# A change to a kernel

A Trainium2 kernel in Tile. Each change is traced through the code before it is run; then its result is given, and at the end why.

## The inputs

From the reference program:

~~~python
D_MODEL = 1024
BATCH = 1
SEQ = 512
DEPTH = 2
N_EVEN = (DEPTH + 1) // 2
N_ODD = DEPTH // 2
NSA_HEADS = 8
HEAD_DIM = 64
KV_GROUPS = 2
HEADS_PER_GROUP = NSA_HEADS // KV_GROUPS
N_BRANCH = 3
CMP_BLOCK = 32
CMP_STRIDE = 16
CMP_HIDDEN = 128
SEL_BLOCK = 64
SEL_TOPK = 8
WINDOW = 512
Q_BLOCK = 128
FORCE_BONUS = 1e4
NEG = -1e30
POOL_WIDTH = D_MODEL // 2
POOL_WINDOWS = (2, 4, 8, 16)
POOL_GROUPS = len(POOL_WINDOWS)
POOL_GROUP_DIM = POOL_WIDTH // POOL_GROUPS
NSA_WIDTH = NSA_HEADS * HEAD_DIM
KV_WIDTH = KV_GROUPS * HEAD_DIM
GATE_WIDTH = NSA_HEADS * N_BRANCH
IN_WIDTH = NSA_WIDTH + N_BRANCH * 2 * KV_WIDTH + GATE_WIDTH + POOL_WIDTH
MIX_WIDTH = NSA_WIDTH + POOL_WIDTH
CONV_WIDTH = 31
FFN_HIDDEN = -(-8 * D_MODEL // (3 * 256)) * 256
kernel_name = "hybrid_nsa_pool_conformer_swiglu"
_drawn_inputs = setup_inputs
def setup_inputs(seed: int = 0) -> dict:
    key = jax.random.key(seed)
    keys = iter(jax.random.split(key, 32))
    def nrm(shape, scale):
        return jax.random.normal(next(keys), shape, jnp.float32) * scale
    def gain(shape):
        return 1.0 + nrm(shape, 0.05)
    dh = HEAD_DIM
    return {
        "x": nrm((BATCH, SEQ, D_MODEL), 1.0),
        "mix_norm": gain((DEPTH, D_MODEL)),
        "ffn_norm": gain((DEPTH, D_MODEL)),
        "nsa_w_in": nrm((N_EVEN, D_MODEL, IN_WIDTH), D_MODEL ** -0.5),
        "cmp_pos_k": nrm((N_EVEN, CMP_BLOCK, dh), 0.1),
        "cmp_pos_v": nrm((N_EVEN, CMP_BLOCK, dh), 0.1),
        "cmp_k_w1": nrm((N_EVEN, CMP_BLOCK * dh, CMP_HIDDEN), (CMP_BLOCK * dh) ** -0.5),
        "cmp_k_w2": nrm((N_EVEN, CMP_HIDDEN, dh), CMP_HIDDEN ** -0.5),
        "cmp_v_w1": nrm((N_EVEN, CMP_BLOCK * dh, CMP_HIDDEN), (CMP_BLOCK * dh) ** -0.5),
        "cmp_v_w2": nrm((N_EVEN, CMP_HIDDEN, dh), CMP_HIDDEN ** -0.5),
        "pool_w": nrm((N_EVEN, POOL_GROUPS, POOL_GROUP_DIM, POOL_GROUP_DIM), POOL_GROUP_DIM ** -0.5),
        "pool_scale": gain((N_EVEN, POOL_WIDTH)),
        "mix_w_out": nrm((N_EVEN, MIX_WIDTH, D_MODEL), MIX_WIDTH ** -0.5),
        "conv_w_pw1": nrm((N_ODD, D_MODEL, 2 * D_MODEL), D_MODEL ** -0.5),
        "conv_b_pw1": nrm((N_ODD, 2 * D_MODEL), 0.02),
        "conv_w_dw": nrm((N_ODD, CONV_WIDTH, D_MODEL), CONV_WIDTH ** -0.5),
        "conv_b_dw": nrm((N_ODD, D_MODEL), 0.02),
        "conv_ln_g": gain((N_ODD, D_MODEL)),
        "conv_ln_b": nrm((N_ODD, D_MODEL), 0.02),
        "conv_w_pw2": nrm((N_ODD, D_MODEL, D_MODEL), D_MODEL ** -0.5),
        "conv_b_pw2": nrm((N_ODD, D_MODEL), 0.02),
        "ffn_w_gate": nrm((DEPTH, D_MODEL, FFN_HIDDEN), D_MODEL ** -0.5),
        "ffn_w_up": nrm((DEPTH, D_MODEL, FFN_HIDDEN), D_MODEL ** -0.5),
        "ffn_w_down": nrm((DEPTH, FFN_HIDDEN, D_MODEL), FFN_HIDDEN ** -0.5),
        "final_norm": gain((D_MODEL,)),
    }
def setup_inputs(seed=0):
    import zlib
    import numpy as np
    out = dict(_drawn_inputs(seed))
    spreads = {}
    factors = {'cmp_pos_k': 25.488,
     'conv_b_pw1': 5.523,
     'conv_b_dw': 3.191,
     'conv_ln_b': 6.6,
     'conv_b_pw2': 4.08}
    for name, (base, spread) in spreads.items():
        noise = np.random.default_rng([zlib.crc32(name.encode()), seed]).standard_normal(out[name].shape)
        drawn = base * np.exp(spread * noise) if base else spread * noise
        out[name] = __import__('jax').numpy.asarray(drawn.astype(out[name].dtype))
    for name, factor in factors.items():
        out[name] = (out[name] * factor).astype(out[name].dtype)
    return out
~~~

## The kernel

This version passes the check below. Parts that the changes do not touch are left out, as marked.

~~~python
from contextlib import ExitStack
import numpy as np
import concourse.bass as bass
from concourse import mybir
F32 = mybir.dt.float32
F32R = mybir.dt.float32r
AF = mybir.ActivationFunctionType
ALU = mybir.AluOpType
PSUM = bass.MemoryType.PSUM
P = 128
T = 512
D = 1024
KT = D // P
TB = T // P
NH = 8
DH = 64
# ... lines 17 to 21 left out
UW = D
POOLW = (2, 4, 8, 16)
ALL = slice(0, T)
# ... lines 25 to 29 left out
C_ATT = 388
# ... lines 31 to 35 left out
C_Q = 1088
# ... lines 37 to 39 left out
V_MN = 0
V_FN = 16
# ... lines 42 to 48 left out
V_BP2 = 332
V_PK = 340
V_PV = 356
NVEC = 372
PH = 4
NTZ = 37 * PH
VT = 5
PRB = 8
SLACK = 1.0
TZLAG = 1
# ... lines 59 to 64 stand in the diff
PREP2 = 17
WB = 3
VERB = True
LOG = []
BANKS = {"A": 2, "B": 3, "C": 2, "D": 1}
LAG = 2
def body(tc, I, out, dbg=None):
    nc = tc.nc
    dbg = dbg or {}
    pins = [False]
    wrote, used, rings = {}, {}, {}
    def tile_of(ap):
        n = ap.tensor.name
        return n if n[:2] != "cp" else f"{n}.{ap.offset}"
    def ready(ap):
        return wrote.get(tile_of(ap), (0.0,))[0]
    class Engine:
# ... lines 82 to 84 left out
        def __getattr__(self, name):
            def emit(*args, **kw):
# ... lines 87 to 92 left out
                waits = [wrote.get(tile_of(a)) for a in aps[parts:]]
                if not parts:
                    waits.append(used.get(tile_of(out)))
                start = max([self.t] + [w[0] + 0.06 for w in waits if w and w[1] is not self])
# ... lines 97 to 108 left out
        def __init__(self, pool, key=None):
            self.pool, self.key = pool, key
        def tile(self, shape, dtype, name, tag=None, bufs=1):
            t = self.pool.tile(shape, dtype, name=name, tag=tag or name, bufs=bufs)
            ring = rings.setdefault((id(self), tag or name), [])
            ring.append(tile_of(t))
            if len(ring) > bufs:
                used[tile_of(t)] = used.get(ring[-1 - bufs])
            return t
    def cols(ap):
        n = 1
        for d in ap.shape[1:]:
            n *= d
        return n
    V = Engine(nc.vector, lambda o, aps, n=0: 0.1 + (n or cols(o)) / 960)
    S = Engine(nc.scalar, lambda o, aps, n=0: (0.11 if len(aps) < 3 else 0.2) + (n or cols(o)) / 1220)
    G = Engine(nc.gpsimd, lambda o, aps, n=0: 0.15 + (n or cols(o)) / 476 + 0.5 * ((n or cols(o)) <= 4))
    V.chain = G.chain = 0.12
    E = Engine(nc.tensor, lambda o, aps, n=0: 0 if n else max(128, cols(o)) * (4 if aps[-1].dtype == F32 else 1) / 2400)
    class Task:
        def __init__(self, engines, end=None, when=None):
            self.engines = engines if isinstance(engines, tuple) else (engines,)
            self.time, self.when, self.begun = end, when, end is not None
        @property
        def end(self):
            return self.when() if self.when else self.time
        @end.setter
        def end(self, v):
            self.time, self.begun = v, True
    queue = []
    DBG = [0]
    slots = {}
# ... lines 141 to 146 left out
    def put(engines, fn, deps=(), prio=0.0, after=(), n=T):
        t = Task(engines)
        t.fn, t.deps, t.prio, t.after, t.steps = fn, deps, prio, after, None
        t.cost = {e: e.cost(None, [], n) for e in t.engines}
        queue.append(t)
        return t
    def slot(tag, bufs):
        ring = slots.setdefault(tag, [])
        free = ring[-bufs] if len(ring) >= bufs else []
        prev = ring[-1][:1] if ring else []
        ring.append([])
        return ring[-1], free, prev
    def plan_run(goal=None):
        while queue and not (goal and all(t.end is not None for t in goal)):
# ... lines 161 to 167 left out
            for e in (E, V, S, G):
                c = None
                for r, t in ready_at:
# ... lines 171 to 173 left out
                    if len(t.engines) > 1:
                        def over(o):
                            wait = sum(u.cost[o] for q, u in ready_at if u is not t and u.engines == (o,) and u.prio < t.prio and q <= o.t + 0.5)
# ... lines 177 to 179 left out
                    key = (max(start, e.t + 0.05), t.prio)
# ... lines 181 to 200 left out
                if what():
                    break
            else:
                idle = [e for e in (V, S) if e.fill]
                if DBG[0] > 3000 and 1:
                    print("STUCK", [(e.t, bool(e.fill)) for e in (E,V,S,G)], slots.keys())
                    for t in queue[:12]: print(t.fn, [e.eng for e in t.engines][:1], t.prio, [d.end for d in flat(t.deps)], [d.end for d in flat(t.after)], getattr(t.fn,'__defaults__',None))
                    raise RuntimeError("no step is ready")
# ... lines 209 to 214 stand in the diff
        return len(units) - 1
    w_in, w_vg = I["w_in"], I["w_vg"]
    u_kc, u_vc = unit(w_in[4]), unit(w_in[5])
    u_q = [unit(w_in[0])]
    u_ks = unit(w_in[6])
    u_c1 = [unit(I["w_c1"][j]) for j in range(4)]
    u_c2 = unit(I["w_c2"])
    u_vg = [unit(w_vg[:, 0:840]), unit(w_vg[:, 840:1680]), unit(w_vg[:, 1680:2240])]
    u_kw = unit(w_in[7])
# ... lines 224 to 234 left out
    u_p1 = [(unit(I["w_p1"][i]), unit(I["w_p1"][KT + i])) for i in range(KT)]
    u_p2 = [[unit(I["w_p2"][j]) for j in range(KT)] for _ in range(2)]
    u_f1 = [(gu_units(1, c), dn_units(1, c)) for c in range(len(FCH))]
    u_last = dn_units(1, len(FCH) - 1)
    with tc.tile_pool(name="cn", bufs=1) as cn, tc.tile_pool(name="wp", bufs=1) as wp, \
            tc.tile_pool(name="xp", bufs=1) as xp, tc.tile_pool(name="ps", bufs=1, space=PSUM) as pp:
        cn, wp, xp, pp = (Timed(v) for v in (cn, wp, xp, pp))
        con = cn.tile([P, C_ATT], F32, name="con")
        vec = cn.tile([P, NVEC], F32, name="vec")
# ... lines 244 to 257 stand in the diff
            while st["high"] < min(n, len(units)):
                i = st["high"]
                load_to(i + 1)
                cols = units[i].shape[1]
                h = wp.tile([P, UW], F32R, name=f"wh{i}", tag="wh", bufs=WB)
                S.activation(h[:, :cols], raws[i][:, :cols], AF.Copy)
                highs[i] = h
                st["high"] += 1
        def low_to(n, e=V):
            while st["low"] < min(n, len(units)):
                i = st["low"]
                high_to(i + 1)
                cols = units[i].shape[1]
                lo = wp.tile([P, UW], F32R, name=f"wl{i}", tag="wl", bufs=WB)
                r, h = raws.pop(i), highs.pop(i)
                e.tensor_tensor(lo[:, :cols], r[:, :cols], h[:, :cols].bitcast(F32), op=ALU.subtract)
                split_units[i] = (h, lo)
                st["low"] += 1
        def get(i, ahead=3):
            low_to(max(i + 1, i + ahead - 1))
# ... lines 278 to 294 stand in the diff
        def mm3(ps, wh, wl, ah, al, first, last):
            E.matmul(ps, wh, ah, start=first, stop=False)
            E.matmul(ps, wh, al, start=False, stop=False)
            E.matmul(ps, wl, ah, start=False, stop=last)
        def linear(ps, w, hs, n=KT, off=0, first=True, last=True):
            wh, wl = w
            for k in range(n):
                c = slice((off + k) * P, (off + k + 1) * P)
                mm3(ps, wh[:, c], wl[:, c], hs[k][0], hs[k][1], first and k == 0, last and k == n - 1)
        def hilo(src, name, pool, tag, bufs, cols=T, g=None):
            h = pool.tile([P, cols], F32R, name=name + "h", tag=tag + "h", bufs=bufs)
            lo = pool.tile([P, cols], F32R, name=name + "l", tag=tag + "l", bufs=bufs)
            split(src, h, lo, g)
            return h, lo
        def split(src, h, lo, g=None):
# ... lines 310 to 315 left out
        def inv_sqrt(acc, eps, tag, bc, seg=ALL, sp=None, bank="D", keep=None):
            n = seg.stop - seg.start
            nb = n // P
            if sp is None:
                sp = psum(bank, "st" + tag, 8)
# ... lines 321 to 336 left out
        class Norm:
            def __init__(self, tag, gcol=None, pool=xp):
                self.tag, self.gcol = tag, gcol
                self.bc = xp.tile([P, T], F32, name="bc" + tag, tag="bc", bufs=1)
                self.acc = xp.tile([P, T], F32, name="acc" + tag, tag="acc", bufs=1)
                if gcol is not None:
                    self.hs = [tuple(pool.tile([P, T], F32R, name=f"xs{tag}{j}{p}", tag="xs" + p, bufs=KT) for p in "hl")
                               for j in range(KT)]
                self.sq, self.r = {}, []
            def add(self, j, seg=ALL):
                self.scalar(j, seg)
                self.vector(j, seg)
# ... lines 349 to 354 left out
                    self.sq[j] = xp.tile([P, T], F32, name=f"sq{self.tag}{seg.start}{j}", tag="sq", bufs=2)
                    S.activation(self.sq[j][:, seg], x[j][:, seg], AF.Square)
            def vector(self, j, seg=ALL):
                if self.gcol is not None:
                    h, lo = (v[:, seg] for v in self.hs[j])
# ... lines 360 to 363 left out
            def stages(self, seg=ALL, bank="D"):
                return inv_sqrt(self.acc, 1e-6, f"{self.tag}{seg.start}", self.bc, seg, bank=bank, keep=self.r)
        def gate_up(l, c, fp, us, nm, hid, seg=ALL, after=None, norm=None):
            n = seg.stop - seg.start
            hs = [tuple(v[:, seg] for v in h) for h in nm.hs]
            bc = nm.bc[:, seg]
            after = after or (lambda: None)
            late = []
            for i in range(FCH[c]):
# ... lines 373 to 375 left out
                h, lo = (v[:, seg] for v in hid[i])
# ... lines 377 to 382 left out
                def gate():
# ... lines 384 to 397 left out
                V.tensor_tensor(a, u_ps, a, op=ALU.mult)
                S.activation(h, a, AF.Copy)
                late.append(lambda a=a, h=h, lo=lo: V.tensor_tensor(lo, a, h.bitcast(F32), op=ALU.subtract))
                if i == FCH[c] - 1:
                    late.pop()()
        def down(l, c, us, hid, seg=ALL, after=None):
            hs = [tuple(v[:, seg] for v in h) for h in hid]
            for j in range(KT):
                d_ps = psum("C", f"d{l}{c}{j}{seg.start}", seg.stop - seg.start)
                linear(d_ps, get(us[j]), hs, n=FCH[c])
# ... lines 408 to 413 stand in the diff
        def dump(name, ap):
# ... lines 415 to 439 stand in the diff
                S.activation(h, c2, AF.Copy)
                V.tensor_tensor(lo, c2, h.bitcast(F32), op=ALU.subtract)
                pab = psum("C", "pab")
                for u in range(4):
                    wh, wl = get(u_c1[u])
                    half = u // 2
                    o = pab[:, half * 256:half * 256 + 256]
                    for i in range(4):
                        a = (u % 2) * 4 + i
                        s0 = 2 * half
                        rh, rl = (v[:, a, s0:s0 + 64].rearrange("p s k -> p (s k)") for v in (h, lo))
                        mm3(o, rh, rl, wh[:, 256 * i:256 * i + 256], wl[:, 256 * i:256 * i + 256], a == 0, a == 7)
                hn = cm.tile([P, T], F32, name="hn")
                S.activation(hn, pab, AF.Copy)
                hp = psum("C", "hp", P)
                for kv in range(2):
                    for half in range(2):
                        E.matmul(hp[:, DH * kv:DH * kv + DH], hn[:, half * 256 + P * kv:half * 256 + P * kv + P],
                                         att[:, C_SEL + P * kv + DH * half:C_SEL + P * kv + DH * half + DH], start=half == 0, stop=half == 1)
# ... lines 459 to 465 stand in the diff
                    linear(ps, w, hs[2 * c:2 * c + 2], n=2, off=2 * c, first=c == 0, last=c == 3)
                    yield
# ... lines 468 to 500 stand in the diff
            gkl = cm.tile([P, 64], F32R, name="gkl")
            gek2 = ge[:, 0]
            S.activation(gkh, gek2, AF.Copy)
            V.tensor_tensor(gkl, gek2, gkh.bitcast(F32), op=ALU.subtract)
            kps = psum("C", "kcmp", 64)
            mm3(kps, c2h[:, 0:P], c2l[:, 0:P], gkh, gkl, True, True)
            kch = at.tile([P, 64], F32R, name="kch")
            kcl = at.tile([P, 64], F32R, name="kcl")
            S.activation(kch, kps, AF.Copy)
            V.tensor_tensor(kcl, kps, kch.bitcast(F32), op=ALU.subtract)
# ... lines 511 to 527 left out
            vh = [at.tile([P, 5, P], F32R, name=f"vh{b}") for b in range(TB)]
            vl = [at.tile([P, 5, P], F32R, name=f"vl{b}") for b in range(TB)]
            for b in range(TB):
                for v in (vh[b], vl[b]):
                    G.memset(v.bitcast(F32)[:, :, 0:DH], 0.0)
            gate = at.tile([P, TB, 24], F32, name="gate")
            vw = [get(u_vg[0], 3), get(u_vg[1], 2), get(u_vg[2], 1)]
            for b in range(TB):
                ps = psum("A", f"v{b}", 280)
                ts = slice(b * P, (b + 1) * P)
                for k in range(KT):
                    wh, wl = vw[k // 3]
                    c = slice((k % 3) * 280, (k % 3 + 1) * 280)
                    E.matmul(ps, hs[k][0][:, ts], wh[:, c], start=k == 0, stop=False)
# ... lines 542 to 554 stand in the diff
            cms.close()
            ips = ExitStack()
            ap = Timed(ips.enter_context(tc.tile_pool(name="ap", bufs=1)))
            o_ps, ct = {}, {}
            def cmp_probs(pr):
                g = pr // 2
                sp = psum("C", f"cs{pr}", 256)
                for b in range(TB):
# ... lines 563 to 573 left out
                m = ap.tile([P, TB, 2], F32, name=f"cm{pr}", tag="cm", bufs=2)
# ... lines 575 to 599 left out
            CHUNKS = ((0,), (1, 3), (2,))
            items = [(pr, s, br) for pr in range(4) for s in range(2) for br in (1, 2)]
            probs, parts = {}, {}
            def scores(n, b):
                pr, s, br = items[n]
# ... lines 605 to 716 left out
            for j in range(KT):
                ps = psum("A", f"op{j}")
                linear(ps, get(u_out[j]), mixed)
                V.tensor_tensor(x[j], ps, x[j], op=ALU.add)
                dump(f"x0_{j}", x[j])
        nm = Norm("f0", V_FN)
        for j in range(KT):
            nm.add(j)
# ... lines 725 to 731 stand in the diff
            return i - VT
        def tap(i, k):
            return vec[:, V_DW + i * CW + k:V_DW + i * CW + k + 1]
        def toeplitz_weights(i, g):
            w = vph[:, NTZ * i0(i) + 36 * g:NTZ * i0(i) + 36 * g + 36].rearrange("p (d a) -> p d a", a=PH)
            G.tensor_tensor(tz[i0(i)][:, g], base.to_broadcast([P, 9, PH, 32]), w.unsqueeze(3).to_broadcast([P, 9, PH, 32]), op=ALU.mult)
        with tc.tile_pool(name="f0", bufs=1) as fp:
            fp = Timed(fp)
            for c in range(len(FCH)):
# ... lines 741 to 746 left out
                if c == len(FCH) - 1:
                    nm = Norm("m1", V_MN + KT)
# ... lines 749 to 755 left out
        hs, bc = nm.hs, nm.bc
        cvs = ExitStack()
        cv = Timed(cvs.enter_context(tc.tile_pool(name="cv", bufs=1)))
        H = T // 2
        z = [cv.tile([P, CW - 1 + T], F32, name=f"z{i}") for i in range(VT)]
        zp = [cv.tile([P, PH, 8 + T // PH], F32, name=f"zp{i}") for i in range(VT, KT)]
        zo = [cv.tile([P, T], F32, name=f"zo{i}") for i in range(VT, KT)]
        for v in z:
            G.memset(v[:, 0:CW - 1], 0.0)
# ... lines 765 to 771 stand in the diff
            v = z[i][:, CW - 1:] if i < VT else zo[i - VT]
            return v[:, seg]
        class Conv:
            def __init__(self, i):
                self.i = i
                self.left = list(range(CW))
                self.ps, self.acc = [], None
                self.turn = self.adds = 0
                jobs.append(self)
            def src(self, k):
# ... lines 782 to 791 left out
            def scalar(self):
                k = self.left.pop()
                if self.acc is None:
                    self.acc = cv.tile([P, T], F32, name=f"cl{self.i}", tag="cl", bufs=2)
                    S.activation(self.acc, self.src(k), AF.Identity, scale=tap(self.i, k), bias=vec[:, V_BDW + self.i:V_BDW + self.i + 1])
                    return
                pr = cv.tile([P, T], F32, name=f"pr{self.i}{k}", tag="pr", bufs=PRB)
# ... lines 799 to 801 left out
                def add(e):
                    e.tensor_tensor(self.acc, self.acc, pr, op=ALU.add)
                    self.adds -= 1
                    adds[0] -= 1
# ... lines 806 to 831 left out
        def scalar_step():
            left = sum(len(j.left) for j in jobs)
            if adds[0] >= PRB or max(G.t, S.t) + (adds[0] + 1) * 1.33 > V.t + left * 0.7 + SLACK:
                return False
            for j in jobs:
                if ready(z[j.i]) > S.t + 0.2 or len(j.left) < 1 + (not j.ps) + (j.acc is None):
                    continue
                if j.acc is None and sum(o.acc is not None for o in jobs) >= 2:
                    continue
                j.scalar()
# ... lines 842 to 873 stand in the diff
                norm = nm.stages()
                a = put(E, lambda e: next(norm), [a], -30)
                a = put(V, lambda e: next(norm), [Task(G, None, lambda: ready(nm.r[0]) if nm.r else None)], -30, after=[a])
            g, g_use = product("B", u_p1[i][1], hs, f"pg{i}", prio + 5.6)
            if i == 0:
                a = put(E, lambda e: next(norm, None), [a], -30)
            ta_use, ta_free, ta_prev = slot("ta", 1)
            tg_use, tg_free, tg_prev = slot("tg", 2)
            tile = {}
# ... lines 883 to 889 stand in the diff
            a_use.append(ta)
            g_use.append(tg)
            sg = put(S, lambda e: e.activation(tile["tg"], tile["tg"], AF.Sigmoid, bias=vec[:, V_BP1 + KT + i:V_BP1 + KT + i + 1]), [tg], prio + 8)
            gates.append(sg)
            def gated(e):
                o = z[i][:, CW - 1:] if i < VT else tile["ta"]
                e.scalar_tensor_tensor(o, tile["ta"], vec[:, V_BP1 + i:V_BP1 + i + 1], tile["tg"], op0=ALU.add, op1=ALU.mult)
                if i < VT:
# ... lines 898 to 903 left out
            def shuffle(g):
                def f(e):
                    for q in range(PH):
                        dst = zp[i - VT][32 * q:32 * q + 32, g, 8:]
                        src = tile["ta"][32 * g:32 * g + 32, q:T:PH]
                        if e is S:
                            S.activation(dst, src, AF.Copy)
                        else:
                            V.tensor_copy(dst, src)
                return f
            sh = [put((V, S), shuffle(g), [zt], prio + 9.5, n=4 * P) for g in range(PH)]
            ta_use += sh
            return sh
        def toeplitz(i, zs, prio):
            parts = ((0, 1, 2), (3,))
            t = None
# ... lines 920 to 935 stand in the diff
                                S.activation(dst, src, AF.Identity, bias=bias)
                            else:
                                V.tensor_scalar(dst, src, bias, None, op0=ALU.add)
                        yield
                t = put(E, f, [zs, free], prio, after=[prev, t])
                un = put((V, S), untangle, [t], prio + 8, n=T)
                un.cost = {V: 0.94 * len(groups), S: len(groups)}
                uses.extend((t, un))
# ... lines 944 to 946 left out
            def f(e):
                if hf not in mu:
                    mu[hf] = psum("DA"[hf], f"mu{hf}", H)
                E.matmul(mu[hf], ones, zc(i, HALF[hf]), start=count[hf] == 0, stop=count[hf] == KT - 1)
                count[hf] += 1
            return put(E, f, [done[i], *mu_free[hf]], prio, after=mu_prev[hf])
        def layer_norm(hf, prio, engs):
# ... lines 954 to 958 left out
            ctr, sums, prev = [], [], []
# ... lines 960 to 970 left out
            for i in range(KT):
                q_use, q_free, q_prev = slot("pr", PRB)
                def center(e, i=i):
                    e.scalar_tensor_tensor(zc(i, seg), mu[hf], -1.0 / D, zc(i, seg), op0=ALU.mult, op1=ALU.add)
                def square(e, i=i):
                    sqs[i] = cv.tile([P, T], F32, name=f"lsq{hf}{i}", tag="pr", bufs=PRB)[:, :H]
                    S.activation(sqs[i], zc(i, seg), AF.Square)
                ctr.append(put(V, center, [mean[hf]], prio + 0.1 * i, n=H))
                sq = put(S, square, [ctr[-1], q_free], prio + 0.1 * i, after=q_prev, n=H)
                q_use.append(sq)
                if hf == 0:
                    if i in PAIRS:
# ... lines 983 to 985 left out
                        sq = t
# ... lines 987 to 992 left out
                    def add(e, i=i):
                        e.tensor_tensor(sqs[0], sqs[0], sqs[i], op=ALU.add)
# ... lines 995 to 1012 left out
            for i in range(KT):
# ... lines 1014 to 1019 left out
                def high(e, i=i, zi=zi):
                    if not yx:
                        yx.extend(tuple(xp.tile([P, T], F32R, name=f"ys{k}{p}", tag="xs" + p, bufs=KT) for p in "hl") for k in range(KT))
                    ys[hf, i] = tuple(v[:, seg] for v in yx[i])
                    if e is S:
                        S.activation(ys[hf, i][0], zi, AF.Copy)
                    else:
                        e.tensor_copy(ys[hf, i][0], zi)
                def low(e, i=i, zi=zi):
                    e.tensor_tensor(ys[hf, i][1], zi, ys[hf, i][0].bitcast(F32), op=ALU.subtract)
# ... lines 1030 to 1033 left out
                lo = put((V, G), low, [h], p + 0.5, n=H)
                res.append([h, lo])
            return res
        def rsqrt_tasks(box, sums, eps, name, prio, free=(), prev=(), tag="C"):
# ... lines 1038 to 1040 left out
            def power(e):
                box["r"] = xp.tile([P, TB], F32, name="r" + name, tag="rr", bufs=2)
                G.tensor_tensor(box["r"][:, 0:2], box["v"][:, 0:2], con[:, C_HALF:C_HALF + 2], op=ALU.pow)
            def diag(e):
                box["dg"] = cv.tile([P, H], F32, name="dg" + name, tag="dg", bufs=1)
                for b in range(2):
                    V.tensor_scalar(box["dg"][:, b * P:(b + 1) * P], ident, box["r"][:, b:b + 1], None, op0=ALU.mult)
            def spread(e):
                box["bp"] = psum(tag, "bp" + name, H)
                E.matmul(box["bp"], ones, box["dg"], start=True, stop=True)
            first = t = put(V, var, [sums], prio, n=2)
# ... lines 1052 to 1059 stand in the diff
        zs = {}
        gates = []
        at_tile = 11.2
        for i in range(KT):
            zs[i] = first_products(i, at_tile * i)
            if i - TZLAG >= VT:
                tzt.append(toeplitz(i - TZLAG, zs[i - TZLAG], at_tile * i + 8))
        for i in range(KT - TZLAG, KT):
            tzt.append(toeplitz(i, zs[i], 91 + i))
        table = cv.tile([P, 1], F32, name="table")
# ... lines 1070 to 1072 left out
        for hf in range(2):
# ... lines 1074 to 1079 left out
        yt = {0: layer_norm(0, 100, None)}
        plan_run(tzt)
        tzs.close()
        nms = ExitStack()
        n1 = Timed(nms.enter_context(tc.tile_pool(name="n1", bufs=1, side="right")))
        nm = Norm("f1", V_FN + KT, n1)
        yt[1] = layer_norm(1, LNB, None)
        accs, fin_stats = [], []
        for hf, seg in enumerate(HALF):
# ... lines 1089 to 1113 stand in the diff
                    V.scalar_tensor_tensor(nm.hs[j][1][:, seg], x[j][:, seg], vec[:, V_FN + KT + j:V_FN + KT + j + 1],
                                           nm.hs[j][0][:, seg].bitcast(F32), op0=ALU.mult, op1=ALU.subtract)
                def square(e, j=j, seg=seg):
                    if j:
                        nm.sq[j] = xp.tile([P, T], F32, name=f"sqf1{seg.start}{j}", tag="sq", bufs=2)
                    S.activation((nm.sq[j] if j else nm.acc)[:, seg], x[j][:, seg], AF.Square)
                def add(e, j=j, seg=seg):
                    e.tensor_tensor(nm.acc[:, seg], nm.acc[:, seg], nm.sq[j][:, seg], op=ALU.add)
                r = put(V, residual, [t], p + 2.5, n=H)
# ... lines 1123 to 1126 left out
                if j:
                    q_use, q_free, q_prev = slot("sq", 2)
                    sq = put(S, square, [r, q_free], p + 3.5 + late, after=q_prev, n=H)
                    acct = put((V, G), add, [sq, acct], p + 4 + late, n=H)
                    q_use.extend((sq, acct))
                else:
                    acct = put(S, square, [r], p + 3.5 + late, n=H)
            if hf == 0:
# ... lines 1135 to 1140 left out
                first, bpt = rsqrt_tasks(box, [t], 1e-6, "f1", 150, tag="D")
                put(S, lambda e: e.activation(nm.bc[:, HALF[0]], box["bp"], AF.Copy), [bpt], 150, n=H)
        plan_run()
        V.fill = S.fill = None
        for j in range(KT):
            dump(f"x2_{j}", x[j])
        pins[0] = False
        E.t = V.t = 0
# ... lines 1149 to 1157 left out
        for hf, us in enumerate((u_f1[-1][1], u_last)):
# ... lines 1159 to 1190 left out
    for pr in range(4):
# ... lines 1192 to 1194 left out
    for kv in range(2):
# ... lines 1196 to 1214 left out
    pos = [a(v)[0].reshape(16, P).T for v in (cmp_pos_k, cmp_pos_v)]
    dw = a(conv_w_dw)[0].reshape(CW, KT, P).transpose(2, 1, 0).reshape(P, KT * CW)
    vec = np.concatenate([_cols(mix_norm), _cols(ffn_norm), _cols(final_norm), _cols(a(pool_scale)[0]),
                          _cols(a(conv_b_pw1)[0]), dw, _cols(a(conv_b_dw)[0]), _cols(a(conv_ln_g)[0]),
                          _cols(a(conv_ln_b)[0]), _cols(a(conv_b_pw2)[0]), pos[0], pos[1]], axis=1)
# ... lines 1220 to 1225 left out
    vph = np.concatenate([t4, b4], axis=2).reshape(P, KT * NTZ)
    c1 = np.concatenate([a(v)[0].reshape(16, P, P) for v in (cmp_k_w1, cmp_v_w1)], axis=2)
    c1 = c1.reshape(4, 4, P, 256).transpose(0, 2, 1, 3).reshape(4, P, 1024)
    c2 = np.concatenate([a(cmp_k_w2)[0]] * 2 + [a(cmp_v_w2)[0]] * 2, axis=1)
# ... lines 1230 to 1245 left out
    I = {k: nc.dram_tensor("in_" + k, v.shape, F32, kind="ExternalInput").ap() for k, v in arrs.items()}
# ... lines 1247 to 1252 left out
~~~

## The check

Each version is built for the chip and then run in the instruction-level simulator with its race detector on. The run must end, and the outputs must be finite and agree with the reference within bounds. A version can fail by a data race, a semaphore race, a deadlock, NaN or inf, wrong values, a read of memory that it has not written, or a refusal by the build. The simulator fills memory that was never written with NaN and refuses most reads of bytes that still belong to an earlier tile. Tile gives a tile its slot at its first write; tiles of one tag take their slots in the order in which the code first writes them, while other ready work may be reordered; a deadlock over slots is found when the kernel is built. The race detector takes semaphore waits and drains, with what follows from them, as order. Queue order serves between TensorE's matmuls and transposes, except in the row-tile case below; on another engine it does not order a compute instruction's write after an earlier compute instruction's read, whatever the distance. It also counts as data races, when nothing orders them, two engines on one PSUM bank and 32-partition quadrant, reads included; two matmuls from different row tiles of one tiling mode into one bank and quadrant; and two Pool instructions in which different Q7 cores both read or both write the same 16 partitions, the cores being counted from each operand's start partition. A wait on an engine's compute instruction covers its earlier compute instructions. Most reads of SBUF or PSUM bytes last written under another tensor's name are refused, padding included.

## Change 1, to the kernel above

~~~diff
--- before.py
+++ after.py
@@ -59,6 +59,8 @@
 MEANS = 97
 LEAD = 2
 LATE1 = 20
+SQP = 8
+SQ0 = "SSSSSSSS"
 ONPOOL = range(105, 140)
 PAIRS = (1, 3)
 LNB = 118
@@ -209,6 +211,13 @@
                 DBG[0] += 1
                 for e in idle:
                     e.t += 0.1
+    loads = [1.7]
+    def fetch(dst, src):
+        nc.sync.dma_start(dst, src)
+        loads[0] = max(loads[0], (used.get(tile_of(dst)) or (0.0,))[0] + 1.5) + cols(dst) * P * 4 / 360e3
+        wrote[tile_of(dst)] = (loads[0] + 1.0, None)
+    def loaded(tile):
+        return Task(S, None, lambda: ready(tile))
     units = []
     def unit(ap):
         units.append(ap)
@@ -244,14 +253,14 @@
         x = [xp.tile([P, T], F32, name=f"x{j}") for j in range(KT)]
         ident = con[:, C_ID:C_ID + P]
         ones = con[:, C_ONE:C_ONE + P]
-        raws, highs, split_units = {}, {}, {}
+        prods, raws, highs, split_units = {}, {}, {}, {}
         st = {"load": 0, "high": 0, "low": 0}
         def load_to(n):
             while st["load"] < min(n, len(units)):
                 i = st["load"]
-                cols = units[i].shape[1]
+                n = units[i].shape[1]
                 r = wp.tile([P, UW], F32, name=f"raw{i}", tag="raw", bufs=3)
-                nc.sync.dma_start(r[:, :cols], units[i])
+                fetch(r[:, :n], units[i])
                 raws[i] = r
                 st["load"] += 1
         def high_to(n):
@@ -278,17 +287,17 @@
             high_to(i + ahead)
             load_to(i + ahead + 2)
             return split_units.pop(i)
-        nc.sync.dma_start(vec, I["vec"])
-        nc.sync.dma_start(x[0], I["x"][0])
+        fetch(vec, I["vec"])
+        fetch(x[0], I["x"][0])
         load_to(1)
         for j in range(1, KT):
-            nc.sync.dma_start(x[j], I["x"][j])
+            fetch(x[j], I["x"][j])
         load_to(2)
-        nc.sync.dma_start(con, I["con"][:, 0:C_ATT])
+        fetch(con, I["con"][:, 0:C_ATT])
         aps = ExitStack()
         at = Timed(aps.enter_context(tc.tile_pool(name="at", bufs=1)))
         att = at.tile([P, NATT], F32, name="att")
-        nc.sync.dma_start(att, I["con"][:, C_ATT:])
+        fetch(att, I["con"][:, C_ATT:])
         load_to(3)
         def psum(tag, name, cols=T):
             return pp.tile([P, cols], F32, name=name, tag=tag, bufs=BANKS[tag])
@@ -408,6 +417,51 @@
                 V.tensor_tensor(x[j][:, seg], d_ps, x[j][:, seg], op=ALU.add)
                 if after:
                     after(j)
+        split_at, uses_of, last_split, begun = {}, {}, [], []
+        def plan_begin():
+            for v in (split_at, uses_of, slots):
+                v.clear()
+            begun[:] = st["high"], st["low"]
+            last_split[:] = Task(S, 0.0), Task(V, 0.0)
+            pins[0] = True
+        def unit_split(i, prio):
+            if i not in split_at:
+                hi = []
+                if i >= begun[0]:
+                    arrived = Task(S, None, lambda: ready(raws[i]) if i in raws else 0.0)
+                    hi = [put(S, lambda e: high_to(i + 1), [uses_of.get(i - WB, []), arrived], prio, after=last_split[:1], n=D)]
+                    last_split[0] = hi[0]
+                def low(e):
+                    low_to(i + 1, e)
+                    load_to(i + 4)
+                lo = []
+                if i >= begun[1]:
+                    lo = [put((V, G) if i in ONPOOL else V, low, [hi, uses_of.get(i - WB, [])], prio, after=last_split[1:], n=D)]
+                    last_split[1] = lo[0]
+                split_at[i] = lo
+                uses_of[i] = []
+            return split_at[i]
+        def product(tag, u, hs, key, prio, deps=(), n=T, by_k=None, lead=None, ahead=4, at=0):
+            uses, free, prev = slot(tag, BANKS[tag])
+            ready_w = [unit_split(u, max(prio - ahead, at)), free, *deps]
+            def f(e, ks=range(KT)):
+                for k in ks:
+                    if k == 0:
+                        prods[key] = psum(tag, key, n)
+                        prods[key, 0] = split_units.pop(u)
+                    linear(prods[key], prods[key, 0], [hs(k) if callable(hs) else hs[k]], n=1, off=k, first=k == 0, last=k == KT - 1)
+                    yield
+            if by_k is None:
+                t = put(E, f, ready_w, prio, after=prev)
+                uses.append(t)
+            else:
+                for k in range(KT):
+                    t = put(E, lambda e, k=k: f(e, (k,)), [ready_w, by_k[k]], prio if lead is None else lead + 0.1 * k, after=[t] if k else prev)
+                    if k == 0:
+                        uses.append(t)
+                uses.append(t)
+            uses_of[u].append(t)
+            return t, uses
         def run(gen):
             for _ in gen:
                 pass
@@ -415,25 +469,90 @@
             if name in dbg:
                 nc.sync.dma_start(dbg[name], ap)
         nm = Norm("m0", V_MN)
-        for j in range(KT):
-            nm.add(j)
-        run(nm.stages())
-        hs, rr, bc = nm.hs, nm.r[0], nm.bc
+        hs, bc = nm.hs, nm.bc
         with aps:
             cms = ExitStack()
             cm = Timed(cms.enter_context(tc.tile_pool(name="cm", bufs=1)))
             c2 = cm.tile([P, 8, 66, 2], F32, name="c2", tag="c2")
+            plan_begin()
+            table = cm.tile([P, 1], F32, name="table0")
+            G.memset(table, 1.0)
+            put(S, lambda e: e.activation(table, table, AF.Square), [], -1, n=1)
+            split_x = []
+            acct = None
+            for j in range(KT):
+                def high(e, j=j):
+                    S.activation(nm.hs[j][0], x[j], AF.Copy, scale=vec[:, V_MN + j:V_MN + j + 1])
+                def low(e, j=j):
+                    V.scalar_tensor_tensor(nm.hs[j][1], x[j], vec[:, V_MN + j:V_MN + j + 1], nm.hs[j][0].bitcast(F32),
+                                           op0=ALU.mult, op1=ALU.subtract)
+                def square(e, j=j):
+                    if j:
+                        nm.sq[j] = xp.tile([P, T], F32, name=f"sqm0{j}", tag="sq", bufs=2)
+                    o = nm.sq[j] if j else nm.acc
+                    if e is S:
+                        S.activation(o, x[j], AF.Square)
+                    else:
+                        e.tensor_tensor(o, x[j], x[j], op=ALU.mult)
+                def add(e, j=j):
+                    e.tensor_tensor(nm.acc, nm.acc, nm.sq[j], op=ALU.add)
+                h = put(S, high, [loaded(x[j])], 1 + 0.1 * j)
+                split_x.append(put(V, low, [h], 1 + 0.1 * j))
+                q_use, q_free, q_prev = slot("sq", 2)
+                sq = put({'S': S, 'G': G}[SQ0[j]], square, [loaded(x[j]), q_free if j else []], SQP + 0.1 * j, after=q_prev if j else ())
+                if j:
+                    acct = put((V, G), add, [sq, acct], SQP + 0.1 * j)
+                    q_use.extend((sq, acct))
+                else:
+                    acct = sq
+            norm = nm.stages()
+            t = put(E, lambda e: next(norm), [acct, loaded(con)], 0)
+            t = put(V, lambda e: next(norm), [Task(G, None, lambda: ready(nm.r[0]) if nm.r else None)], 0, after=[t])
+            bct = put(E, lambda e: next(norm, None), [t], 0)
             for kv, u in enumerate((u_kc, u_vc)):
-                ps = psum("A", f"c{kv}")
-                linear(ps, get(u), hs)
+                t, uses = product("A", u, hs, f"c{kv}", 5 * kv, by_k=split_x, ahead=5)
+                pos = vec[:, V_PK + 16 * kv:V_PK + 16 * kv + 16].rearrange("p (h a) -> p a h", h=2)
+                G.tensor_copy(c2[:, :, 0:66:65, kv], vec[:, V_PK + 16 * kv:V_PK + 16 * kv + 16].rearrange("p (h a) -> p a h", h=2))
+                def phases(e, kv=kv):
+                    for g in range(2):
+                        for par in range(2):
+                            q0, o0 = g * DH, par * DH
+                            src = prods[f"c{kv}"][q0:q0 + DH, :].rearrange("p (m e two) -> p two e m", e=8, two=2)[:, par]
+                            sc = bc[q0:q0 + DH, :].rearrange("p (m e two) -> p two e m", e=8, two=2)[:, par]
+                            V.tensor_tensor(c2[o0:o0 + DH, :, 1 + 32 * g:33 + 32 * g, kv], src, sc, op=ALU.mult)
+                            yield
+                uses.append(put(V, phases, [t, bct], 5 * kv + 5))
+            qs, kk = {}, {}
+            def q_split(pr, src):
+                q = xp.tile([P, T], F32, name=f"qf{pr}", tag="sq", bufs=2)
+                V.scalar_tensor_tensor(q, src, att[:, C_Q + pr:C_Q + pr + 1], bc, op0=ALU.mult, op1=ALU.mult)
+                s = at.tile([P, 2, T], F32R, name=f"qs{pr}")
+                S.activation(s[0:DH, 0], q[0:DH], AF.Copy)
+                S.activation(s[DH:P, 1], q[DH:P], AF.Copy)
+                V.tensor_tensor(s[DH:P, 0], q[0:DH], s[0:DH, 0].bitcast(F32), op=ALU.subtract)
+                V.tensor_tensor(s[0:DH, 1], q[DH:P], s[DH:P, 1].bitcast(F32), op=ALU.subtract)
+                qs[pr] = s
+            def k_split(br, src):
+                k = xp.tile([P, T], F32, name=f"kf{br}", tag="sq", bufs=2)
+                V.tensor_tensor(k, src, bc, op=ALU.mult)
+                kk[br] = []
                 for g in range(2):
-                    for par in range(2):
-                        q0, o0 = g * DH, par * DH
-                        src = ps[q0:q0 + DH, :].rearrange("p (m e two) -> p two e m", e=8, two=2)[:, par]
-                        sc = bc[q0:q0 + DH, :].rearrange("p (m e two) -> p two e m", e=8, two=2)[:, par]
-                        V.tensor_tensor(c2[o0:o0 + DH, :, 1 + 32 * g:33 + 32 * g, kv], src, sc, op=ALU.mult)
-                pos = vec[:, V_PK + 16 * kv:V_PK + 16 * kv + 16].rearrange("p (h a) -> p a h", h=2)
-                G.tensor_copy(c2[:, :, 0:66:65, kv], pos)
+                    h = at.tile([P, T], F32R, name=f"kh{br}{g}")
+                    lo = at.tile([P, T], F32R, name=f"kl{br}{g}")
+                    a = slice(g * DH, (g + 1) * DH)
+                    b = slice((1 - g) * DH, (2 - g) * DH)
+                    S.activation(h[a], k[a], AF.Copy)
+                    S.activation(h[b], k[a], AF.Copy)
+                    V.tensor_tensor(lo[a], k[a], h[a].bitcast(F32), op=ALU.subtract)
+                    V.tensor_tensor(lo[b], k[a], h[a].bitcast(F32), op=ALU.subtract)
+                    kk[br].append((h, lo))
+            t, uses = product("B", u_q[0], hs, "q0", 10, ahead=5)
+            uses.append(put(V, lambda e: q_split(0, prods["q0"]), [t, bct, acct, loaded(att)], 15))
+            q_done = uses[-1]
+            t, uses = product("B", u_ks, hs, "k1", 15, ahead=5)
+            uses.append(put(V, lambda e: k_split(1, prods["k1"]), [t, bct, q_done], 20))
+            plan_run()
+            pins[0] = False
             def cmp_hidden():
                 h = cm.tile([P, 8, 66, 2], F32R, name="c2h")
                 lo = cm.tile([P, 8, 66, 2], F32R, name="c2l")
@@ -459,7 +578,6 @@
                 ge = cm.tile([P, 2, DH], F32, name="ge")
                 S.activation(ge.rearrange("p k n -> p (k n)"), hp, AF.Gelu_apprx_tanh)
                 return ge
-            qs = {}
             def steps(ps, u):
                 w = get(u)
                 for c in range(4):
@@ -468,33 +586,7 @@
             def make_q(pr):
                 ps = psum("A", f"q{pr}")
                 yield from steps(ps, u_q[pr])
-                q = xp.tile([P, T], F32, name=f"qf{pr}", tag="sq", bufs=2)
-                V.scalar_tensor_tensor(q, ps, att[:, C_Q + pr:C_Q + pr + 1], bc, op0=ALU.mult, op1=ALU.mult)
-                s = at.tile([P, 2, T], F32R, name=f"qs{pr}")
-                S.activation(s[0:DH, 0], q[0:DH], AF.Copy)
-                S.activation(s[DH:P, 1], q[DH:P], AF.Copy)
-                V.tensor_tensor(s[DH:P, 0], q[0:DH], s[0:DH, 0].bitcast(F32), op=ALU.subtract)
-                V.tensor_tensor(s[0:DH, 1], q[DH:P], s[DH:P, 1].bitcast(F32), op=ALU.subtract)
-                qs[pr] = s
-            def make_k(u, br):
-                ps = psum("A", f"k{br}")
-                linear(ps, get(u), hs)
-                k = xp.tile([P, T], F32, name=f"kf{br}", tag="sq", bufs=2)
-                V.tensor_tensor(k, ps, bc, op=ALU.mult)
-                r = []
-                for g in range(2):
-                    h = at.tile([P, T], F32R, name=f"kh{br}{g}")
-                    lo = at.tile([P, T], F32R, name=f"kl{br}{g}")
-                    a = slice(g * DH, (g + 1) * DH)
-                    b = slice((1 - g) * DH, (2 - g) * DH)
-                    S.activation(h[a], k[a], AF.Copy)
-                    S.activation(h[b], k[a], AF.Copy)
-                    V.tensor_tensor(lo[a], k[a], h[a].bitcast(F32), op=ALU.subtract)
-                    V.tensor_tensor(lo[b], k[a], h[a].bitcast(F32), op=ALU.subtract)
-                    r.append((h, lo))
-                return r
-            run(make_q(0))
-            kk = {1: make_k(u_ks, 1)}
+                q_split(pr, ps)
             ge = cmp_hidden()
             c2h, c2l = get(u_c2)
             gkh = cm.tile([P, 64], F32R, name="gkh")
@@ -542,13 +634,15 @@
                     E.matmul(ps, hs[k][0][:, ts], wl[:, c], start=False, stop=False)
                     E.matmul(ps, hs[k][1][:, ts], wh[:, c], start=False, stop=k == KT - 1)
                 src = ps[:, 0:256].rearrange("p (v d) -> p v d", v=4)
-                S.activation(vh[b][:, 0:4, DH:P], src, AF.Copy, scale=rr[:, b:b + 1])
-                V.scalar_tensor_tensor(vl[b][:, 0:4, DH:P], src, rr[:, b:b + 1], vh[b].bitcast(F32)[:, 0:4, DH:P],
+                S.activation(vh[b][:, 0:4, DH:P], src, AF.Copy, scale=nm.r[0][:, b:b + 1])
+                V.scalar_tensor_tensor(vl[b][:, 0:4, DH:P], src, nm.r[0][:, b:b + 1], vh[b].bitcast(F32)[:, 0:4, DH:P],
                                                op0=ALU.mult, op1=ALU.subtract)
-                V.tensor_scalar(gate[:, b], ps[:, 256:280], rr[:, b:b + 1], None, op0=ALU.mult)
+                V.tensor_scalar(gate[:, b], ps[:, 256:280], nm.r[0][:, b:b + 1], None, op0=ALU.mult)
             S.activation(gate, gate, AF.Sigmoid)
             gv = gate.rearrange("p b (h c) -> p c h b", c=3)
-            kk[2] = make_k(u_kw, 2)
+            pk = psum("A", "k2")
+            linear(pk, get(u_kw), hs)
+            k_split(2, pk)
             dump("gate", gate)
             def vf(v):
                 return v.rearrange("p v d -> p (v d)")
@@ -725,7 +819,7 @@
         tzs = ExitStack()
         tzp = Timed(tzs.enter_context(tc.tile_pool(name="tz", bufs=1, side="right")))
         vph = tzp.tile([P, NTZ * (KT - VT)], F32, name="vph")
-        nc.sync.dma_start(vph, I["vph"][:, NTZ * VT:])
+        fetch(vph, I["vph"][:, NTZ * VT:])
         tz = [tzp.tile([P, PH, 9, PH, 32], F32, name=f"tz{i}") for i in range(VT, KT)]
         base = con[:, C_REP:C_REP + P].rearrange("p (o a b) -> p o a b", o=1, a=PH)
         def i0(i):
@@ -765,7 +859,7 @@
         for v in zp:
             G.memset(v[:, :, 0:8], 0.0)
         bl = cv.tile([P, T], F32, name="bl")
-        ps, mu, ys, yx = {}, {}, {}, []
+        mu, ys, yx = {}, {}, []
         jobs, done = [], {i: [Task(V)] if i < VT else [] for i in range(KT)}
         adds = [0, 0]
         def zc(i, seg):
@@ -842,32 +936,6 @@
                 return True
             return False
         V.fill, S.fill = vector_step, scalar_step
-        def unit_split(i, prio):
-            if i not in split_at:
-                hi = [] if i < begun[0] else [put(S, lambda e: high_to(i + 1), [uses_of.get(i - WB, [])], prio, after=last_split[:1], n=D)]
-                if hi:
-                    last_split[0] = hi[0]
-                def low(e):
-                    low_to(i + 1, e)
-                    load_to(i + 4)
-                lo = [] if i < begun[1] else [put((V, G) if i in ONPOOL else V, low, [hi, uses_of.get(i - WB, [])], prio, after=last_split[1:], n=D)]
-                if lo:
-                    last_split[1] = lo[0]
-                split_at[i] = lo
-                uses_of[i] = []
-            return split_at[i]
-        def product(tag, u, hs, key, prio, deps=(), n=T):
-            uses, free, prev = slot(tag, BANKS[tag])
-            def f(e):
-                ps[key] = psum(tag, key, n)
-                w = split_units.pop(u)
-                for k in range(KT):
-                    linear(ps[key], w, hs[k:k + 1], n=1, off=k, first=k == 0, last=k == KT - 1)
-                    yield
-            t = put(E, f, [unit_split(u, prio - 4), free, *deps], prio, after=prev)
-            uses_of[u].append(t)
-            uses.append(t)
-            return t, uses
         def first_products(i, prio):
             a, a_use = product("A", u_p1[i][0], hs, f"pa{i}", prio)
             if i == 0:
@@ -883,7 +951,7 @@
             def scaled(name, src, bufs):
                 def f(e):
                     tile[name] = cv.tile([P, T], F32, name=f"{name}{i}", tag=name, bufs=bufs)
-                    e.tensor_tensor(tile[name], ps[src], bc, op=ALU.mult)
+                    e.tensor_tensor(tile[name], prods[src], bc, op=ALU.mult)
                 return f
             ta = put(V, scaled("ta", f"pa{i}", 1), [a, ta_free], prio + 3, after=ta_prev)
             tg = put(V, scaled("tg", f"pg{i}", 2), [g, tg_free, ta], prio + 8, after=tg_prev)
@@ -920,16 +988,16 @@
             for b, groups in enumerate(parts):
                 uses, free, prev = slot("AB"[b], BANKS["AB"[b]])
                 def f(e, b=b, groups=groups):
-                    ps["tz", i, b] = psum("AB"[b], f"tz{i}{b}", len(groups) * P)
+                    prods["tz", i, b] = psum("AB"[b], f"tz{i}{b}", len(groups) * P)
                     for j, g in enumerate(groups):
                         for d in range(9):
-                            E.matmul(ps["tz", i, b][:, j * P:j * P + P], tz[i - VT][:, g, d].rearrange("p a b -> p (a b)"),
+                            E.matmul(prods["tz", i, b][:, j * P:j * P + P], tz[i - VT][:, g, d].rearrange("p a b -> p (a b)"),
                                      zp[i - VT][:, g, d:d + P], start=d == 0, stop=d == 8)
                         yield
                 def untangle(e, b=b, groups=groups):
                     for j, g in enumerate(groups):
                         for p in range(PH):
-                            src = ps["tz", i, b][32 * p:32 * p + 32, j * P:j * P + P]
+                            src = prods["tz", i, b][32 * p:32 * p + 32, j * P:j * P + P]
                             bias = vph[32 * p:32 * p + 32, NTZ * i0(i) + 36 * PH + g:NTZ * i0(i) + 36 * PH + g + 1]
                             dst = zo[i - VT][32 * g:32 * g + 32, p:T:PH]
                             if e is S:
@@ -1052,8 +1120,7 @@
             t = put(G, power, [t], prio, n=2)
             t = put(V, diag, [t], prio, n=H)
             return first, put(E, spread, [t, *free], prio, after=prev)
-        split_at, uses_of, last_split = {}, {}, [Task(S, 0.0), Task(V, 0.0)]
-        begun = (st["high"], st["low"])
+        plan_begin()
         count = [0, 0]
         mu_free, mu_prev, mean = [[], []], [[], []], [[], []]
         y_free, tzt = [], []
@@ -1089,25 +1156,11 @@
             acct = None
             for j in range(KT):
                 p = 110 + 24 * hf + 2.6 * j
-                u = u_p2[hf][j]
                 key = f"p2{hf}{j}"
-                uses, free, prev = slot("B", BANKS["B"])
-                sp = unit_split(u, max(p - PREP2, 107.5))
-                t = None
-                for k in range(KT):
-                    def f(e, k=k, u=u, key=key, hf=hf):
-                        if k == 0:
-                            ps[key] = psum("B", key, H)
-                            ps[key, 0] = split_units.pop(u)
-                        linear(ps[key], ps[key, 0], [ys[hf, k]], n=1, off=k, first=k == 0, last=k == KT - 1)
-                    lead = hf == 0 and j < LEAD
-                    t = put(E, f, [sp, free, yt[hf][k]], 109 + k * 0.1 + j * 0.01 if lead else p + 0.01 * k, after=prev if k == 0 else [t])
-                    if k == 0:
-                        uses.append(t)
-                uses.append(t)
-                uses_of[u].append(t)
+                t, uses = product("B", u_p2[hf][j], lambda k, hf=hf: ys[hf, k], key, p, n=H, by_k=yt[hf],
+                                  lead=109 + j * 0.01 if hf == 0 and j < LEAD else None, ahead=PREP2, at=107.5)
                 def residual(e, j=j, seg=seg, key=key):
-                    V.scalar_tensor_tensor(x[j][:, seg], ps[key], vec[:, V_BP2 + j:V_BP2 + j + 1], x[j][:, seg], op0=ALU.add, op1=ALU.add)
+                    V.scalar_tensor_tensor(x[j][:, seg], prods[key], vec[:, V_BP2 + j:V_BP2 + j + 1], x[j][:, seg], op0=ALU.add, op1=ALU.add)
                 def high(e, j=j, seg=seg):
                     S.activation(nm.hs[j][0][:, seg], x[j][:, seg], AF.Copy, scale=vec[:, V_FN + KT + j:V_FN + KT + j + 1])
                 def low(e, j=j, seg=seg):
~~~

### Trace

1. The hunks in order.
   - Constants SQP and SQ0.
   - `fetch`/`loaded`: a timed `nc.sync.dma_start`, plus a marker task.
   - `load_to`: local `cols` becomes `n`, and `fetch` is called; tag "raw", 3 bufs.
   - The loads of vec, x, con and att go through `fetch`.
   - `unit_split` and `product` move up and `plan_begin` is new; `product` gains `by_k`, `lead` and a callable `hs`.
   - The m0 norm, c0, c1, q0 and k1 become planned tasks. Tags are "sq" (2), PSUM A (2), B (3), D (1).
   - `make_k` becomes `k_split`; `rr` becomes `nm.r[0]`.
   - vph goes through `fetch`; the dict `ps` becomes `prods`.
   - The pw2 loop calls `product`.

2. `load_to` first. `while st["load"] < min(n, len(units)):` now has `n = units[i].shape[1]` in its body, which overwrites the bound. At `load_to(1)`: load=0 < 1, so unit 0 is fetched and n becomes its width, which `UW = D` suggests is 1024. The test is then load=1 < min(1024, len(units)), which is true. The widths in view are 840, 560 (from `w_vg[:, 1680:2240]`) and 256 for c2 at the least; `ONPOOL = range(105, 140)` suggests 140 units or more. So the first call traces the DMAs of essentially all units, ahead of x[1] and con.

3. Is that a slot deadlock? raw3 needs the slot of raw0. The readers of raw0 are `S.activation(h[:, :cols], raws[i]...)` and the subtract in `low_to`, traced later. A tile's release depends on all its accessors, and the slot is given at the first write, so tracing raw3 before raw0's readers does not overwrite raw0. Those readers need only raw0, wh0 and wl0. raw3, raw4 and raw5 follow from units 0, 1 and 2. raw6 needs unit 3 split, which needs wl0 free, so the matmuls of unit 0, so x[0..7]. The DMAs of x[1..7] are traced after raw6 but have another tag, and all their slots are free. They are ready work that may overtake the blocked raw6. No instruction of unit i depends on a raw tile above i, so the dependency graph has no cycle. A cycle would arise only if the sync queue had to keep trace order; by the stated rule it need not. This closes, with a residue of risk.

4. Are the data right? `raws[i] = r` is keyed by unit, and `high_to` and `low_to` take the same i. Later `load_to` calls do nothing. Each raw is written once under its own name and read by its own unit. The modelled arrivals become large (about 1.5 us per unit, so x[1] past 200 us), but `loaded` and `arrived` return floats in either case. They only shift the plan's order.

5. Does `fetch` see the function `cols`? `load_to` no longer has a local `cols`; in `high_to` and `low_to` it is local. `fetch` takes `body`'s function, and `cols(dst)` works on tiles and slices, as `ap.shape[1:]` shows. `wrote[...] = (time, None)` fits `w[1] is not self`.

6. Unit splits in the first plan. `begun` = (0, 0), and units 0, 1, 2, 3 are requested in the order kc, vc, q, ks. Unit 3 takes `uses_of.get(0)`, a list filled by `uses_of[u].append(t)` when c0's product was made. `last_split` chains the order of the highs and of the lows. Afterwards get(4) lowers 4 and 5 and makes high 6: three wh tiles, with wh3 already fully traced. Order holds.

7. `product` with `by_k`: the k loop calls `f(e, (k,))`, a generator that at k=0 makes the PSUM tile and pops the unit, with start at k=0 and stop at k=7. `after=[t]` chains k=1..7. For c0, hs[k] is written by `high` (S) and `low` (V), and `split_x[k]` is the low task, which depends on the high. Tile adds the semaphores.

8. The "sq" ring. j=0 opens an empty entry and writes `nm.acc` instead of an sq tile. j=1 and j=2 get free slots (`ring[-2]` at j=2 is the empty entry). j=3 gets the entry of j=1, which holds its square and add. That matches two bufs. qf0 comes after `acct`, so all squares and adds are traced; kf1 comes after `q_done`. kf2 and the later qf tiles run in code order.

9. The norm: three steps of `nm.stages()`, E then V then E, the second waiting for `nm.r`. `first_products` uses the same three steps. con (ident, ones) is gated by `loaded(con)` in the model and by Tile's dependency on the chip. `nm.acc` is complete through the `acct` chain: j=0 writes it, and j=1..7 add on V or G.

10. c2 coverage: columns 0 and 65 come from the Pool copy out of vec, columns 1..64 from `phases` for both g, par and kv. `c2[o0:o0 + DH, ...]` covers both partition halves. The readers in `cmp_hidden` are traced after `plan_run()`. No byte is left unwritten. Pool reads only SBUF there.

11. Late binding. `high`, `low`, `square` and `add` bind j; `phases` binds kv. The norm lambdas read `norm` and `nm` during `plan_run()`, before `nm = Norm("f0", ...)`. `bc` in `q_split` is still m0's when `make_q` runs in attention. `nm.r[0]` in the V projection is still m0's. `table` is set by memset before its Square.

12. Operands. Each moved V instruction has at most one PSUM input: `q_split` takes src from PSUM with att and bc in SBUF, and `phases` has one PSUM input and one SBUF input. For GpSimd the Trainium skill forbids PSUM; `add` and the table memset use SBUF only. The PSUM tiles are written by E and read by V through Tile's dependencies, which also keep two engines off one bank, the collision hazard the Trainium skill describes under PSUM.

13. The conv part. `prods` is renamed in `scaled`, `toeplitz`, `untangle` and `residual`. Left-out lines could still read `ps`; the printed lines do not show it. `plan_begin()` clears `slots` where no task of the second plan has yet been put. In pw2, `lambda k, hf=hf: ys[hf, k]` binds hf; `lead` 109+0.01j+0.1k equals the old value; p without 0.01k is kept in order by `after=[t]`; `ahead=PREP2, at=107.5` reproduces the old split priority.

14. Space: cm gains a `[P, 1]` tile; xp, wp and at keep their tags and sizes.

15. Weighing. The riskiest new access is the early DMA of raw3 and beyond, caused by the clobbered `n`. It is closed by the release that depends on all accessors and by the x loads being free to overtake, so a deadlock at build is the main way to fail. The rest traces clean. The forecast is a pass.

Verdict before the run: it passes the check (chance of passing: 66 in 100).

### Result

The version read memory that it had not written, or went out of bounds.

~~~text
RuntimeError: Attempt to read data for sbuf tensor xsm01h_506 (id: 226) accessed memory that's uninitialized
~~~

## Trying a fix

The message names `xsm01h`: norm m0, tile 1, part h, so `hs[1][0]`. Only `high` for j=1 writes it, after `loaded(x[1])`. In `load_to`, `n = units[i].shape[1]` overwrites the bound, so `load_to(1)` fetches nearly every unit between x[0] and x[1]. The model then has raw2 long before x[1]. `product("B", u_q[0], hs, "q0", 10, ahead=5)` waits only for its unit and slot, not for `split_x`, so the planner emits it first: k=0 finds x[0] split, and k=1 reads an unwritten tile. Tile cannot order a read before a write that comes later in the code. The repair restores the load bound and makes the order explicit. `q0` and `k1` both get `split_x`; `k1` has had that order only through `uses_of` of unit 0.

~~~diff
--- before.py
+++ after.py
@@ -259,7 +259,7 @@
             while st["load"] < min(n, len(units)):
                 i = st["load"]
-                n = units[i].shape[1]
+                width = units[i].shape[1]
                 r = wp.tile([P, UW], F32, name=f"raw{i}", tag="raw", bufs=3)
-                fetch(r[:, :n], units[i])
+                fetch(r[:, :width], units[i])
                 raws[i] = r
                 st["load"] += 1
@@ -547,8 +547,8 @@
                     V.tensor_tensor(lo[b], k[a], h[a].bitcast(F32), op=ALU.subtract)
                     kk[br].append((h, lo))
-            t, uses = product("B", u_q[0], hs, "q0", 10, ahead=5)
+            t, uses = product("B", u_q[0], hs, "q0", 10, deps=split_x, ahead=5)
             uses.append(put(V, lambda e: q_split(0, prods["q0"]), [t, bct, acct, loaded(att)], 15))
             q_done = uses[-1]
-            t, uses = product("B", u_ks, hs, "k1", 15, ahead=5)
+            t, uses = product("B", u_ks, hs, "k1", 15, deps=split_x, ahead=5)
             uses.append(put(V, lambda e: k_split(1, prods["k1"]), [t, bct, q_done], 20))
             plan_run()
~~~

Every low task follows its high task, so waiting for all eight entries of `split_x` puts both writes of each hs tile before `q0` and `k1`. The restored bound loads raw3 only after the lowering of unit 0, which suits three raw buffers. No tile or byte is added, and the new edges close no cycle, since `split_x` waits only for x. The remaining risk is a fault in the planned norm or in a left-out line that this read hid. Chance of passing: 85 in 100.

The patched version passed the check.

The message and the printed calls point to the missing `split_x`, and the pass agrees with it, though the version was not run on a chip. The patch cures the fault; on `k1` it adds explicit order only. The pass does not show whether the restored bound in `load_to` would have been enough for this check; only the `split_x` edge keeps `q0` in order whatever the planner picks. That `q0` was emitted first rests on left-out planner lines. "Tile cannot order a read before a write that comes later in the code" is false: Tile does so, which leaves the read without data.

## Why change 1 failed

The plan fixes trace order, and Tile derives dependencies from that order: a read traced before the write of its tile gets no wait for that write. Before the change, `nm.add(j)` for every j stood ahead of the products, so each product read tiles already written. A chip would be harmed: the matmul would use old SBUF bytes, with the write placed after it.

The trace in hindsight. Step 7 examined only c0, where `by_k` supplies `split_x[k]`; what it says holds there, but step 15's "The rest traces clean" took the other products on trust and was false. The q0 and k1 calls were visited only for their unit splits and for the readers of their results (steps 6, 8, 11, 12), never for who writes `hs` first. Expanding `ready_w` for "q0" gives a unit split, a free slot and an empty `deps`.

Step 4 was also false in saying that the late arrivals "only shift the plan's order": here that order decides which dependency exists. It had the number needed, x[1] past 200 us in the model, and did not ask what E could pick meanwhile.

The deadlock risk of steps 3 and 15 did not come about: the failing version, with the clobbered `n`, got through the build and stopped on a read, so step 15 was wrong to call it the main way to fail. The patched version restores the bound and no longer makes those early loads. Step 6's ring reasoning holds, and the wait of unit 3 on `uses_of.get(0)` is what protected k1.

To carry over. When straight-line code becomes tasks whose trace order a planner picks, list for each task every tile it reads and, unless the write is traced before the plan runs, find the dependency, direct or through a chain, on the task that writes it; a sibling call with an extra argument such as `by_k` proves nothing for a call without it.
